# A change to a kernel

A Trainium2 kernel in Tile. Each change is traced through the code before it is run; then its result is given, and at the end why.

## The inputs

From the reference program:

~~~python
D_MODEL = 1024
BATCH = 1
SEQ = 256
DEPTH = 2
F32 = jnp.float32
CTX_LEN = 256
GRID_W = 64
N_EVEN = (DEPTH + 1) // 2
N_ODD = DEPTH // 2
N_MOD = 6
NORM_EPS = 1e-6
ML_HEADS = 4
ML_DH = 128
ML_W = ML_HEADS * ML_DH
ML_CHUNK = 64
AT_HEADS = 8
AT_KV = 2
AT_G = AT_HEADS // AT_KV
AT_DH = 64
AT_W = AT_HEADS * AT_DH
AT_KVW = AT_KV * AT_DH
Q_BLOCK = 128
ROPE_THETA = 10000.0
ROPE_NF = AT_DH // 4
EV_SPLITS = (ML_W, 2 * ML_W, 3 * ML_W, 4 * ML_W, 4 * ML_W + 4 * ML_HEADS,
             4 * ML_W + 4 * ML_HEADS + AT_W, 4 * ML_W + 4 * ML_HEADS + AT_W + AT_KVW)
EV_IN = 4 * ML_W + 4 * ML_HEADS + AT_W + 2 * AT_KVW
EV_MIX = ML_W + AT_W
S5_W = 512
S5_GSIZE = 16
S5_GROUPS = S5_W // S5_GSIZE
S5_N = 64
S5_CHUNK = 128
SSD_HEADS = 8
SSD_P = 64
SSD_W = SSD_HEADS * SSD_P
SSD_G = 2
SSD_N = 128
SSD_CONV = 3
SSD_CHUNK = 128
SSD_CONV_CH = SSD_W + 2 * SSD_G * SSD_N
OD_SPLITS = (S5_W, S5_W + SSD_W, S5_W + SSD_W + SSD_CONV_CH)
OD_MIX = S5_W + SSD_W
MOE_GROUPS = 4
~~~

The reference program's inputs, by name, type and shape:

~~~text
x: float32 [1, 256, 1024]
c: float32 [1, 1024]
ctx: float32 [1, 256, 1024]
c_ctx: float32 [1024]
ada_w: float32 [2, 1024, 6144]
ada_b: float32 [2, 6144]
norm_mix: float32 [2, 1024]
norm_ffn: float32 [2, 1024]
ev_w_in: float32 [1, 1024, 2832]
ev_w_out: float32 [1, 1024, 1024]
ml_gate_b: float32 [1, 16]
ml_norm: float32 [1, 512]
at_q_norm: float32 [1, 64]
at_k_norm: float32 [1, 64]
od_w_in: float32 [1, 1024, 2064]
od_w_out: float32 [1, 1024, 1024]
s5_a_re: float32 [1, 2, 32, 64]
s5_a_im: float32 [1, 2, 32, 64]
s5_log_dt: float32 [1, 2, 32]
s5_b_re: float32 [1, 2, 32, 64, 16]
s5_b_im: float32 [1, 2, 32, 64, 16]
s5_c_re: float32 [1, 2, 32, 16, 64]
s5_c_im: float32 [1, 2, 32, 16, 64]
s5_d: float32 [1, 512]
s5_glu_w: float32 [1, 512, 512]
s5_glu_b: float32 [1, 512]
ssd_conv_w: float32 [1, 3, 1024]
ssd_conv_b: float32 [1, 1024]
ssd_dt_bias: float32 [1, 2, 8]
ssd_a_log: float32 [1, 2, 8]
ssd_d: float32 [1, 8]
ssd_norm: float32 [1, 512]
moe_gr_w: float32 [2, 1024, 4]
moe_gr_b: float32 [2, 4]
moe_er_w: float32 [2, 1024, 16]
moe_er_b: float32 [2, 16]
moe_w_gate: float32 [2, 16, 1024, 512]
moe_w_up: float32 [2, 16, 1024, 512]
moe_w_down: float32 [2, 16, 512, 1024]
~~~

## The kernel

This version passes the check below. Parts that the changes do not touch are left out, as marked.

~~~python
import math
from itertools import chain, cycle
from contextlib import ExitStack, contextmanager
import concourse.bass as bass
import concourse.tile as tile
from concourse import mybir
from concourse._compat import with_exitstack
from concourse.bass import ds
F32 = mybir.dt.float32
F32R = mybir.dt.float32r
BF = mybir.dt.bfloat16
I32 = mybir.dt.int32
# ... lines 13 to 18 left out
D = 1024
KD = 8
T = 512
NT = 4
EPS = 1e-6
NEG = -1.0e30
class Net:
    def __init__(self, ctx, tc, a):
# ... lines 27 to 29 left out
        self.const = ctx.enter_context(tc.tile_pool(name="const", bufs=1))
# ... lines 31 to 46 left out
    def t(self, tag, shape, dt=F32):
        p, sb = next(x for x in reversed(self.pools) if tag in x[1])
        if isinstance(sb[tag], str):
            return self.t(sb[tag], shape, dt)
        if not isinstance(sb[tag], int):
            return self.t(next(sb[tag]), shape, dt)
        return p.tile(list(shape), dt, name=self.nm(tag), tag=tag, bufs=sb[tag])
    def skip(self, tag, n):
        for _ in range(n):
            self.t(tag, [128, 1])
    def ps(self, shape=(128, 512), tag="ps", dt=F32):
        if isinstance(self.npb[tag], str):
            tag = self.npb[tag]
        return self.pp.tile(list(shape), dt, name=self.nm("ps"), tag=tag, bufs=self.npb[tag])
# ... lines 61 to 68 left out
    def rsqrt(self, out, v, scale=1.0):
# ... lines 70 to 83 left out
    def setup(self):
# ... lines 85 to 92 left out
        self.ident = c.tile([128, 128], F32, name="ident")
        nc.vector.tensor_scalar(self.ident, jp, 0.0, None, op0=ALU.is_equal)
# ... lines 95 to 101 left out
    def x(self, i):
        return self.xs[i // 2][:, i % 2, :]
# ... lines 104 to 120 left out
    def ada_a(self, l):
# ... lines 122 to 139 left out
        sc = self.const.tile([128, 2, KD], F32, name=self.nm("sc"), tag="scc", bufs=2)
# ... lines 141 to 175 left out
        for _ in range(n):
# ... lines 177 to 215 left out
                p = self.ps(tag=("ps", "a", "b")[kp % 3])
# ... lines 217 to 232 left out
    def h1T(self, out, xT, sh, sc, chunked=False):
# ... lines 234 to 253 left out
class Even(Net):
# ... lines 255 to 295 left out
    def tra(self, p, hT, w, c0, t0=0):
        for k in range(KD):
            self.mm3(p, [z[:, k, c0:c0 + 128] for z in w], self.hk(hT, k, slice(t0, T)), k == 0, k == KD - 1)
    def attn_prep(self, ax, i, qT, kT, va):
        nc = self.nc
        ss = self.sm.tile([128, 10], F32, name=self.nm("qss"), tag="qss")
        for c0, h0, h1 in ((16, 0, 8), (528, 8, 10)):
# ... lines 303 to 311 left out
        for j, (c0, nh) in enumerate(((16, 8), (528, 2))):
            src = ax[:, c0:c0 + 64 * nh]
            dst = self.t("s2", [128, 512])[:, :64 * nh]
# ... lines 315 to 415 left out
    def mlstm(self, cols, nM, qT, kT, v1, hh):
# ... lines 417 to 419 left out
        for h in range(ML_H):
            W = []
# ... lines 422 to 443 left out
            for sb in range(4):
# ... lines 445 to 447 left out
                for d in range(2):
                    w, offs, _ = W[d]
# ... lines 450 to 452 left out
            for tb in range(4):
                pn = self.ps([128, 2, 129], "b")
                for d in range(2):
                    w, _, where = W[d]
# ... lines 457 to 514 left out
        for j, dst in enumerate((qT, kT)):
# ... lines 516 to 550 left out
    def out_proj0(self, mix):
# ... lines 552 to 554 left out
        ws = []
# ... lines 556 to 578 left out
                p = self.ps([128, 256], ("ps", "a")[c4 % 2])
# ... lines 580 to 589 left out
    def layer0(self):
        with self.phase("E", dict(ps=2, a=2, b=2, o=1, d=1), wh=2, wl=2), self.sub("Eh", hT=4), \
# ... lines 592 to 600 left out
            xT = [self.t("m8", [128, 4, T]) for _ in range(2)]
# ... lines 602 to 621 left out
NE = 16
BESIDE = (1, 1, 1, 1, 1, 1, 2, 2, 3, 3, 4, 4, 6, 5, 0, 0)
class Moe(Even):
# ... lines 625 to 650 left out
    def moe_prep(self, l, nt, conds, hold):
# ... lines 652 to 664 left out
        for c in conds[::-1]:
# ... lines 666 to 673 left out
            for v in (2, 1):
                self.after(nc.sync.dma_start(t[:, 2 - v, :], self.md[l][c:c + 1, v * D:(v + 1) * D].to_broadcast([128, D])), *hold)
            self.As[c] = t[:, 0, :], t[:, 1, :]
        self.lg = self.const.tile([128, nt, 20], F32, name=self.nm("lg"), tag="lg", bufs=1)
    def moe_norm(self, l, j, i, chunk, ss, last):
# ... lines 679 to 685 left out
        xT = self.t("s2", [128, 2, 128])
        for k in range(2):
            self.after(nc.tensor.transpose(q[:, k, :], x[:, chunk * 256 + k * 128:chunk * 256 + k * 128 + 128], self.ident), self.lastM)
        nc.vector.tensor_copy(xT, q)
        for k in range(2):
            kk = 2 * chunk + k
            nc.tensor.matmul(p, xT[:, k, :], self.rwA[c][:, kk, :], start=(kk == 0), stop=(kk == KD - 1))
        f = slice(chunk * 256, chunk * 256 + 256)
        if last and l:
# ... lines 695 to 699 left out
        nc.vector.tensor_scalar(v[:, 1:2], v[:, 0:1], 1.0 / D, EPS, op0=ALU.mult, op1=ALU.add)
# ... lines 701 to 703 left out
        h = self.t("s4", [128, D]) if l == 0 else self.hN[:, j, :]
        if last and l:
            for f in (slice(0, 512), slice(512, 1024)):
                nc.vector.scalar_tensor_tensor(h[:, f], h[:, f], r, self.As[c][1][:, f], op0=ALU.mult, op1=ALU.add)
        elif last:
            nc.scalar.activation(h, x, AF.Copy, scale=r)
# ... lines 710 to 716 left out
    def route(self, lg, nt):
# ... lines 718 to 733 left out
        w = self.const.tile([128, 2, nt], F32, name=self.nm("wj"), tag="wj", bufs=1)
# ... lines 735 to 761 left out
    def ranks(self, nt, V=True):
# ... lines 763 to 775 left out
    def slots(self, nt, C, rnd, tag=""):
        nc, sm = self.nc, self.sm
        p = self.ps([C, 32], "tr")
        for j in range(2):
            for i in range(nt):
                o = sm.tile([128, C], BF, name=self.nm("oh"), tag="ohs", bufs=3)
                nc.vector.tensor_scalar(o, self.slot[:, :C], self.rank[j][:, i:i + 1], float(-C * rnd), op0=ALU.subtract, op1=ALU.is_equal)
# ... lines 783 to 797 left out
    def expert_w(self, l, e, eng=None):
        nc, a = self.nc, self.a
        eng, self.lastD = iter(eng or [nc.sync] * 6), []
        gu = [[self.t("w", [128, 4, 512]) for _ in range(2)] for _ in range(2)]
        wd = [self.t("w", [128, 2, D]) for _ in range(2)]
        for h in range(2):
            for t, nm in zip(gu, ("moe_w_gate", "moe_w_up")):
                self.lastD.append(next(eng).dma_start(t[h], a[nm][l, ds(e, 1)].rearrange("o (p h k) f -> p (o h) k f", h=2, k=4)[:, h]))
        for h in range(2):
            self.lastD.append(next(eng).dma_start(wd[h], a["moe_w_down"][l, ds(e, 1)].rearrange("o (h p k) f -> (o h) p k f", h=2, k=2)[h]))
        return (lambda k: gu[0][k // 4][:, k % 4, :], lambda k: gu[1][k // 4][:, k % 4, :], lambda h, k: wd[h][:, k, :])
    def gather(self, gi, C):
        nc = self.nc
        xg = self.t("xg", [C, D])
        self.lastG = nc.gpsimd.indirect_dma_start(out=xg, out_offset=None, in_=self.h2d[:, :],
                                                  in_offset=bass.IndirectOffsetOnAxis(ap=gi, axis=0))
        xv = xg.rearrange("q (d b) -> q b d", b=KD)
        xT = self.t("xT", [128, KD, C])
        for q in range(2):
            p = self.ps([128, 4, C], "x")
            for k in range(4):
                nc.tensor.transpose(p[:, k, :], xv[:, 4 * q + k, :], self.ident[:C, :C])
            if q:
                nc.scalar.copy(xT[:, 4:8, :], p)
            else:
                nc.vector.tensor_copy(xT[:, 0:4, :], p)
        return xT
    def expert_up(self, xT, ws, C, tag="s2", ps="gu"):
        nc = self.nc
        wg, wu, _ = ws
        P = self.ps(tag=ps)
        Q = self.ps([128, 256], ps) if C > 64 else None
        for k in range(KD):
            for j in range(4):
                self.up = nc.tensor.matmul(P[32 * j:32 * j + 32, :], xT[:, k, 32 * (j % 2):32 * (j % 2) + 32], (wg, wu)[j // 2](k),
                                           start=(k == 0), stop=(k == KD - 1))
            for j in range(4 if C > 64 else 0):
                nc.tensor.matmul(Q[32 * j:32 * j + 32, :], xT[:, k, 64:96], (wg, wu)[j // 2](k)[:, (j % 2) * 256:(j % 2) * 256 + 256],
                                 start=(k == 0), stop=(k == KD - 1))
        act = []
        for p, n in ((P, 512), (Q, 256))[:1 + (C > 64)]:
# ... lines 839 to 843 left out
    def expert_down(self, act, ws, si, C):
        nc, wd = self.nc, ws[2]
        tr = self.ps([128, 384], "tr")
        n1 = 384 if C > 64 else 256
        for n in range(4):
            h, kk = divmod(n, 2)
            nc.tensor.transpose(tr[:, n * 64:n * 64 + 64], act[0][:, h * 256 + kk:(h + 1) * 256:2], self.ident[0:64, 0:64])
        for kk in range(2 if C > 64 else 0):
            nc.tensor.transpose(tr[:, 256 + kk * 64:320 + kk * 64], act[1][:, kk::2], self.ident[0:64, 0:64])
        aT = self.t("aT", [128, 384])
        nc.vector.tensor_copy(aT[:, :n1], tr[:, :n1])
        O = self.ps(tag="o")
        O2 = self.ps([128, 256], "o") if C > 64 else None
        for n in range(4):
            h, kk = divmod(n, 2)
            for j in range(4):
                hf, b = divmod(j, 2)
                nc.tensor.matmul(O[32 * j:32 * j + 32, :], aT[:, n * 64 + 32 * b:n * 64 + 32 * b + 32], wd(h, kk)[:, hf * 512:hf * 512 + 512],
                                 start=(n == 0), stop=(n == 3))
            o = 256 + kk * 64 + 32 * h
            for c in range(4 if C > 64 else 0):
                nc.tensor.matmul(O2[32 * c:32 * c + 32, :], aT[:, o:o + 32], wd(h, kk)[:, c * 256:c * 256 + 256],
                                 start=(n == 0), stop=(n == 3))
        y = self.t("y2", [128, 512])
        nc.scalar.copy(y, O)
# ... lines 869 to 880 left out
    def overflow(self, l, tiles, C, ci, g=None):
        nc, nt = self.nc, len(tiles)
# ... lines 883 to 885 left out
        with self.tc.If(cnt > C):
            self.to_dram(l, nt)
            gt = self.dr.tile([NE, R, C], I32, name=self.nm("gt"))
            st = self.dr.tile([NE, R, 128, nb], I32, name=self.nm("st"))
# ... lines 890 to 894 left out
            with self.tc.For_i(0, NE) as e:
                ws = self.expert_w(l, e)
# ... lines 897 to 900 left out
                for r in range(R):
                    xT = self.gather(gi[:, r:r + 1], C)
                    self.scats = []
                    self.expert_down(self.expert_up(xT, ws, C, "xg", "gu" if l else "o"), ws, [si[:, r, b:b + 1] for b in range(nb)], C)
            self.combine(tiles, l, g)
        self.yd, self.scats = yd, []
    def to_dram(self, l, nt):
        nc = self.nc
        self.yd = self.dr.tile([2 * nt * 128, D], F32, name=self.nm("yd"))
        z = self.t("xg", [128, D])
        nc.gpsimd.memset(z, 0.0)
        if l:
            self.ranks(nt)
            self.h2d = self.dr.tile([nt * 128, D], F32, name=self.nm("h2d"))
        for j in range(nt):
            if l:
                nc.sync.dma_start(self.h2d[j * 128:(j + 1) * 128, :], self.hN[:, j, :])
            for k in range(2):
                nc.sync.dma_start(self.yd[j * 256 + 128 * k:j * 256 + 128 * k + 128, :], z)
    def last_rows(self, nt, C):
        nc, e = self.nc, NE - 1
        w = self.sm.tile([128, 2, nt], F32, name=self.nm("wl"), tag="wl", bufs=1)
        for j in range(2):
            nc.vector.tensor_mul(w[:, j, :], self.wj[:, j, :], self.OH[j][:, :, e])
        nc.vector.tensor_add(w[:, 0, :], w[:, 0, :], w[:, 1, :])
        S = self.t("s2", [128, 512])
        p, pw = self.ps([C, nt, 128], "tr"), self.ps([C, 1], "x")
        for i in range(nt):
            o = S[:, i * 128:i * 128 + C]
# ... lines 930 to 941 stand in the diff
            h, kk = divmod(n, 2)
            nc.tensor.transpose(tr[:, n * 64:n * 64 + 64], act[0][:, h * 256 + kk:(h + 1) * 256:2], self.ident[0:64, 0:64])
        for kk in range(2):
            nc.tensor.transpose(tr[:, 256 + kk * 64:320 + kk * 64], act[1][:, kk::2], self.ident[0:64, 0:64])
# ... lines 946 to 960 stand in the diff
            nc, nt, C, l, beside = self.nc, NT, 96, 0, self.odd_tables()
            ws = {0: self.expert_w(l, 0)}
            self.wj, ci = self.route(self.lg, nt)
            self.ranks(nt)
            gi, si = self.slots(nt, C, 0)
            self.scats = []
            ws[1] = self.expert_w(l, 1, [nc.sync] * 3 + [nc.gpsimd] * 3)
            pre = self.lastD[3:]
            xT, gs = [], []
            for e in range(2):
                xT.append(self.gather(gi[:, e:e + 1], C))
                gs.append(self.lastG)
            for d in pre:
                self.after(d, gs[1])
            self.gathered = gs[1]
            act = None
            for e in range(NE):
                if e + 2 < NE:
                    with self.tc.high_priority(offset=200):
                        xT.append(self.gather(gi[:, e + 2:e + 3], C))
                if e not in ws:
                    ws[e] = self.expert_w(l, e)
                if e:
                    self.expert_down(act, ws[e - 1], [si[:, b, e - 1:e] for b in range(2)], C)
                act = self.expert_up(xT[e], ws[e], C)
                if e == 14:
                    dst, sc = self.last_rows(nt, C)
                for _ in range(BESIDE[e]):
                    next(beside, None)
            for _ in beside:
                pass
            self.s5_cad()
            self.overflow(l, range(nt), C, ci)
            ys = [self.t("w", [128, 2, D]) for _ in range(6)]
            ys = ys[:2] + ys[4:]
            for j in range(nt):
                self.load_y([ys[j][:, k] for k in range(2)], j)
# ... lines 998 to 1041 stand in the diff
        for k in range(2):
            self.nc.sync.dma_start(y[k], self.yd[j * 256:(j + 1) * 256, :].rearrange("(p j) f -> p j f", j=2)[:, k])
    def combine(self, tiles, l, g=None):
        nc, w = self.nc, self.wj
        for j, i in enumerate(tiles):
            y = [self.t("xg", [128, D]) for _ in range(2)]
            self.load_y(y, j)
            r = 0 if i < 2 else 1
            nc.scalar.activation(y[0], y[0], AF.Copy, scale=w[:, 0, j:j + 1])
            nc.vector.scalar_tensor_tensor(y[0], y[1], w[:, 1, j:j + 1], y[0], op0=ALU.mult, op1=ALU.add)
            if g is None:
                nc.sync.dma_start(y[1], self.gate(l, r))
            nc.gpsimd.tensor_mul(y[0], y[0], g[r] if g else y[1])
            nc.vector.tensor_add(self.x(i), self.x(i), y[0])
    def slot_cols(self, nt, w):
        nc, sm = self.nc, self.sm
        self.ranks(nt, False)
        p = self.ps([128, 2, 16], "o")
# ... lines 1060 to 1067 left out
        sc = sm.tile([128, 2, 16], F32, name=self.nm("scol"), tag="scol", bufs=1)
        nc.vector.tensor_copy(sc, p)
        return sc
    def pick(self, e0, nt):
# ... lines 1072 to 1078 left out
        xT = self.t("xT", [128, KD, 256])
        for kp in range(KD // 2):
# ... lines 1081 to 1086 left out
            o = xT[:, 2 * kp:2 * kp + 2, :]
# ... lines 1088 to 1091 left out
        return [xT[:, :, 64 * i:64 * i + 64] for i in range(4)]
    def expert_tr(self, act):
        nc = self.nc
        tr = self.ps([128, 256], "o")
        for n in range(4):
            h, kk = divmod(n, 2)
            self.after(nc.tensor.transpose(tr[:, n * 64:n * 64 + 64], act[0][:, h * 256 + kk:(h + 1) * 256:2], self.ident[0:64, 0:64]), self.up)
        aT = self.t("aT", [128, 256])
        nc.vector.tensor_copy(aT, tr)
        return aT
    def expert_out(self, aT, ws, e, sc):
        nc, wd = self.nc, ws[2]
        dst = self.t("D", [128, 256], F32R)
        nc.vector.tensor_scalar(dst, self.trow, sc[:, 0, e:e + 1], None, op0=ALU.is_equal)
        O = self.ps(tag="o")
        for n in range(4):
            h, kk = divmod(n, 2)
            for j in range(4):
                hf, b = divmod(j, 2)
                nc.tensor.matmul(O[32 * j:32 * j + 32, :], aT[:, n * 64 + 32 * b:n * 64 + 32 * b + 32], wd(h, kk)[:, hf * 512:hf * 512 + 512],
                                 start=(n == 0), stop=(n == 3))
        y = [self.t(t, [128, 512], F32R) for t in ("yh", "yl")]
        nc.scalar.activation(y[0], O, AF.Copy, scale=sc[:, 1, e:e + 1])
        nc.vector.scalar_tensor_tensor(y[1], O, sc[:, 1, e:e + 1], y[0].bitcast(F32), op0=ALU.mult, op1=ALU.subtract)
        return y, dst
    def expert_sum(self, r, acc, first, last):
        y, dst = r
        for j in range(len(acc)):
            for z in range(2):
                for hf in range(2):
                    h = slice(64 * hf, 64 * hf + 64)
                    self.nc.tensor.matmul(acc[j][hf], dst[h, j * 128:(j + 1) * 128], y[z][h, :], start=(first and z == 0), stop=(last and z == 1))
    def moe1(self, out):
        nc, nt, C = self.nc, 2, 64
        self.yd = None
        with self.phase("M1", dict(gu=2, x=1, o=1, acc=4, tr="o"), wb=2), self.sub("M1h", hs=2), self.sub("M1e", we=2), \
                self.sub("M1d", xT=2, S=2, s2=3, aT=2, yh=2, yl=2, D=2, tr=1, y2="yh", xg="w", cy="w"), self.sub("M1w", wd=2), \
                self.sub("M1a", wa=6), self.sub("M1c", wc=4, w=cycle(["wc"] * 4 + ["wa"] * 6 + ["wb"] * 2 + ["we"] * 2 + ["wd"] * 2)):
            with self.tc.high_priority(offset=2000):
                ws = {0: self.expert_w(1, 0, [nc.gpsimd] * 4 + [nc.sync] * 2)}
# ... lines 1132 to 1135 left out
            self.hs = [self.t("hs", [128, nt, D], F32R) for _ in range(2)]
            for j in range(nt):
                for f in (slice(0, 512), slice(512, 1024)):
                    nc.scalar.copy(self.hs[0][:, j, f], self.hN[:, j, f])
                    nc.gpsimd.tensor_sub(self.hs[1][:, j, f], self.hN[:, j, f], self.hs[0][:, j, f].bitcast(F32))
            self.wj, ci = self.route(self.lg, nt)
            xT = self.pick(0, nt)
            sc = self.slot_cols(nt, self.wj)
            acc = [[self.ps(tag="acc") for _ in range(2)] for _ in range(nt)]
            act, res = None, []
            for e in range(NE + 2):
                if e < NE:
                    if e % 4 == 2 and e + 2 < NE:
                        xT += self.pick(e + 2, nt)
                    if e not in ws:
                        ws[e] = self.expert_w(1, e)
                    if e == NE - 1:
                        g = self.t("w", [128, D])
                        nc.sync.dma_start(g, self.md[1][1:2, 3 * D:4 * D].to_broadcast([128, D]))
                prev = act
                if e < NE - 1:
                    act = self.expert_up(xT[e], ws[e], C)
                if 0 < e <= NE:
                    aT = self.expert_tr(prev)
                if e > 1:
                    self.expert_sum(res.pop(0), acc, e == 2, e == NE + 1)
                if 0 < e <= NE:
                    res.append(self.expert_out(aT, ws[e - 1], e - 1, sc))
                if e == NE - 1:
                    act = self.expert_up(xT[e], ws[e], C)
            self.overflow(1, (2, 3), C, ci, {1: g})
            for j in range(nt):
                for hf in range(2):
                    f = slice(512 * hf, 512 * hf + 512)
                    t = self.t("s2", [128, 512])
                    nc.vector.tensor_mul(t, acc[j][hf], g[:, f])
                    x = self.x(2 + j)[:, f]
                    (nc.gpsimd if hf else nc.vector).tensor_add(x, x, t)
# ... lines 1174 to 1178 left out
class Odd(Moe):
    def sm_t(self, shape, tag, dt=F32, bufs=1):
        return self.sm.tile(list(shape), dt, name=self.nm(tag), tag=tag, bufs=bufs)
    def exp_acc(self, out, x):
# ... lines 1183 to 1187 left out
        nc.vector.tensor_scalar(t[1], t[1], 12582912.0, None, op0=ALU.subtract)
# ... lines 1189 to 1209 left out
    def sincos(self, s, c, th):
        nc, sh = self.nc, list(th.shape)
        k, r, q = (self.sm_t(sh, f"sc{i}") for i in range(3))
        nc.vector.tensor_scalar(k, th, 1.0 / (2 * PI), 12582912.0, op0=ALU.mult, op1=ALU.add)
        nc.vector.tensor_scalar(k, k, 12582912.0, None, op0=ALU.subtract)
# ... lines 1215 to 1251 left out
    def s5_params(self):
        nc, raw, br, ld = self.nc, self.raw, self.br, self.ld
        p = self.ps([128, 2, 32], "tr")
        for j in range(2):
            nc.tensor.transpose(p[:, j, :], raw[:, j, :], self.ident[:32, :32])
# ... lines 1257 to 1309 left out
    def s5_v(self, d):
        V = [self.t("v", [128, 16, 8, 16]) for _ in range(2)]
# ... lines 1312 to 1321 left out
    def s5_min(self, V, tags):
        nc, mi = self.nc, []
        for r in range(2):
            m = self.t(tags[r], [128, 16, 128])
            for q in range(4):
                p = self.ps(tag="gu")
                for j in range(4):
                    nc.tensor.transpose(p[:, j * 128:(j + 1) * 128], V[r][:, 4 * q + j].rearrange("p s c -> p (s c)"), self.ident)
                nc.scalar.copy(m[:, 4 * q:4 * q + 4, :].rearrange("p h n -> p (h n)"), p)
                yield
# ... lines 1332 to 1338 left out
    def s5_c(self, j):
        nc = self.nc
        p = self.ps([128, 4, 128], "tr")
        for q in range(4):
            self.after(nc.tensor.transpose(p[:, q, :], self.cr[:, j, q], self.ident), self.up)
        nc.scalar.mul(self.ct[:, j].rearrange("p d h c -> p (d h c)"), p.rearrange("p q f -> p (q f)"), (1.0, -1.0)[j])
    def s5_ca(self, d, r, tags, eng):
        ca, t = self.t(tags[0], [128, 16, 8, 16]), None
        n = len(eng)
        for k, e in enumerate(eng):
            h = slice(16 * k // n, 16 * (k + 1) // n)
            sh = [128, 16 // n, 8, 16]
            b = [self.pw[:, 1:9, j, d * 16:(d + 1) * 16].rearrange("p e h -> p h e")[:, h, :, None].to_broadcast(sh) for j in range(2)]
            c = [self.ct[:, j, d, h, None, :].to_broadcast(sh) for j in range(2)]
            t = self.t(tags[1], sh)
            e.tensor_mul(ca[:, h], c[r], b[0])
            e.tensor_mul(t, c[1 - r], b[1])
            (e.tensor_sub if r else e.tensor_add)(ca[:, h], ca[:, h], t)
            yield
        self.cas.append((self.cad[2 * d + r], ca.rearrange("p h e c -> p (h e c)")))
    def s5_cad(self):
        for o, i in self.cas:
            self.nc.sync.dma_start(o, i)
        self.cas = []
    def s5_intra(self, tb):
# ... lines 1364 to 1367 left out
        for x in range(4):
            for gp in range(2):
                p = self.ps([128, 240], "ps")
                h = slice(gp * 64, gp * 64 + 64)
# ... lines 1372 to 1389 left out
                yield
# ... lines 1391 to 1394 left out
        yield
    def s5_out(self, d, tag):
        ca = [self.t(tag, [128, 16, 8, 16]) for _ in range(2)]
        for r in range(2):
            self.nc.sync.dma_start(ca[r].rearrange("p h e c -> p (h e c)"), self.cad[2 * d + r])
        return ca
    def s5_skew(self):
        mt = [self.t(tag, [128, 4, 4, 128]) for tag in ("E", "LL")]
        for g in range(2):
            for s in range(8):
                self.nc.sync.dma_start(mt[g][16 * s:16 * s + 16], self.ed[:, 4 * g:4 * g + 4, :, (7 - s) * 16:(7 - s) * 16 + 128])
        return mt
    def od_w(self, c0):
        w = self.t("w", [128, KD, 128])
        self.nc.sync.dma_start(w, self.a["od_w_in"][0].rearrange("(p k) f -> p k f", k=KD)[:, :, c0:c0 + 128])
        hi, lo = (self.t(t, [128, KD, 128], F32R) for t in ("wh", "wl"))
        self.split(hi, lo, w, self.nc.gpsimd)
        return hi, lo
    def tok(self, hT, k, t0=0):
        return [h[k // 4][:, k % 4, :].rearrange("q (s c) -> q c s", s=8)[:, t0 // 8:, :] for h in hT]
    def trc(self, p, hT, w, t0=0):
        for k in range(KD):
# ... lines 1417 to 1423 stand in the diff
        for hf in range(2):
            w = w if hf == 0 else self.u_w(1)
            for sp in range(4):
# ... lines 1427 to 1432 stand in the diff
                    if j:
                        nc.scalar.copy(o, i)
                    else:
                        nc.vector.tensor_copy(o, i)
            for q in range(2):
                p = self.ps([128, 8, 64], "b")
                for j in range(8):
                    nc.tensor.transpose(p[:, j, :], u2[hf][:, 8 * q + j].rearrange("p s c -> p (s c)"), self.ident[:64, :64])
                o = U[:, 16 * hf + 8 * q:16 * hf + 8 * q + 8, :]
                self.lastU = nc.scalar.copy(o, p) if q else nc.vector.tensor_copy(o, p)
        return U
    def s5_x(self, d, mi, U, xs):
        nc = self.nc
        for r in range(2):
            for q in range(2):
                p = self.ps([128, 8, 64], ("a", "b")[q])
                for j in range(8):
                    gh = 8 * q + j
                    for gp in range(2):
                        self.after(nc.tensor.matmul(p[gp * 64:gp * 64 + 64, j, :], mi[r][:, gh, gp * 64:gp * 64 + 64],
                                                    U[:, 16 * gp + gh, :], start=True, stop=True), self.lastU)
# ... lines 1454 to 1461 left out
    def s5_scan(self, xs):
        nc, x = self.nc, xs.rearrange("p d r j h -> p (d r) j h")
        def step(l, a, b, n, tag):
            t = self.t(tag, [128, 2, 4, n, 16])
            for f in range(2) if n > 1 else (slice(0, 2),):
# ... lines 1467 to 1472 left out
        for l in range(5):
            w = 2 << l
            for c in range(0, SEGS, 4 * w):
                n = min(4, SEGS // w)
                step(l, x[:, :, c + w // 2 - 1:c + n * w:w], x[:, :, c + w - 1:c + n * w:w], n, "s2" if n > 1 else "sct")
# ... lines 1478 to 1483 left out
    def s5_y(self, U, xs, tb):
        nc = self.nc
        pg = self.pg = [self.ps(tag="a") for _ in range(2)]
        for n in range(5):
            for x in range(4):
                for gp in range(2):
                    h = slice(gp * 64, gp * 64 + 64)
                    for q in range(4):
                        gh = 4 * x + q
                        if n == 4:
                            lhs, rhs = U[:, 16 * gp + gh, 32:64], tb[2][gp][:, x, q, :]
                        else:
                            d, r = divmod(n, 2)
# ... lines 1497 to 1503 left out
                if x % 2:
                    yield
    def s5_gelu(self):
        nc, pg = self.nc, self.pg
        g2 = self.t("xsT", [128, 2, 1024])
# ... lines 1509 to 1513 left out
        for hf in range(2):
            p = self.ps(tag="b")
            for t in range(4):
                nc.tensor.transpose(p[:, t * 128:(t + 1) * 128], gl[:, 4 * hf + t].rearrange("p g x c -> p (g x c)"), self.ident)
            o = gT[:, :, 4 * hf:4 * hf + 4, :].rearrange("p q t k -> p t q k")
            i = p.rearrange("p (t q k) -> p t q k", t=4, q=4)
            if hf:
# ... lines 1521 to 1538 left out
    def s5_glu(self, gT, w, mix):
        nc, (wp, bc) = self.nc, w
        for r in range(4):
# ... lines 1542 to 1544 left out
            s = self.t("s2", [128, 256])
            nc.scalar.activation(s, p, AF.Sigmoid, bias=bc[:, r:r + 1])
            nc.vector.tensor_mul(mix[:, r, :].rearrange("p (k t) -> p t k", t=8), s.rearrange("p (t k) -> p t k", t=8), gT[:, r])
    def ssd_consts(self):
        nc, a = self.nc, self.a
        cr = self.t("cy", [4, D])
# ... lines 1551 to 1554 left out
        yield
        p = self.ps([128, 8, 4], "tr")
        for b in range(8):
            self.after(nc.tensor.transpose(p[:, b, :], cr[:, b * 128:(b + 1) * 128], self.ident[:4, :4]), self.up)
# ... lines 1559 to 1563 left out
    def ssd_loads(self):
# ... lines 1565 to 1574 left out
        nc.vector.tensor_reduce(idq, self.ident.rearrange("p (q z c) -> p c q z", q=4, z=2)[:, :, :, 0], axis=AX.X, op=ALU.add)
        self.dk = dk, idq
    def conv(self, hT, blk, out, t0=0):
# ... lines 1578 to 1580 left out
        self.trc(p, hT, self.od_w(1024 + 128 * blk), t0)
        t = self.t("s2", [128, 512])[:, :n]
        nc.scalar.activation(t, p, AF.Identity, bias=self.cw[:, blk, 3:4], scale=self.cw[:, blk, 1:2])
# ... lines 1584 to 1587 left out
    def ssd_dt(self, hT, R):
# ... lines 1589 to 1591 left out
        wd = self.t("wh", [128, KD, 128], F32R)
        nc.gpsimd.memset(wd.bitcast(F32), 0.0)
        nc.scalar.copy(wd[:, :, 0:128], wd.bitcast(F32))
        self.split(wd[:, :, 0:16], wd[:, :, 16:32], wr)
        p = self.ps()
        for k in range(KD):
            for z in range(2):
                nc.tensor.matmul(p, wd[:, k, :], self.tok(hT, k)[z], start=(k == 0 and z == 0), stop=(k == KD - 1 and z == 1))
        dr = self.t("s2", [32, 512])
        nc.vector.tensor_copy(dr, p[0:32, :])
        p = self.ps([128, NT, 2, 16], "o")
        for i in range(NT):
            nc.tensor.transpose(p[:, i].rearrange("p j e -> p (j e)"), dr[:, i * 128:(i + 1) * 128], self.ident[:32, :32])
# ... lines 1605 to 1609 left out
        nc.vector.scalar_tensor_tensor(e, mn, 2.0, dt, op0=ALU.mult, op1=ALU.subtract)
# ... lines 1611 to 1633 left out
        for i in range(2):
            nc.tensor.transpose(p[:, i * 128:(i + 1) * 128], acs[:, 2 + i, :], self.ident)
        ar = self.t("s2", [16, 256])
# ... lines 1637 to 1639 left out
        R["ab"] = [self.t(tag, [128, 16, 128]) for tag in ("v", "acsb")]
# ... lines 1641 to 1656 left out
    def ssd_in(self, hT, R):
        nc = self.nc
        xsT = self.t("xsT", [128, 4, T])
        R["xs"] = xs = self.t("v", [128, NT, 512])
        for b in range(4):
            self.conv(hT, b, xsT[:, b, :])
        for i in range(NT):
            p = self.ps(tag=("a", "b")[i % 2])
            for b in range(4):
                nc.tensor.transpose(p[:, b * 128:(b + 1) * 128], xsT[:, b, i * 128:(i + 1) * 128], self.ident)
# ... lines 1667 to 1672 left out
        for g in range(2):
            self.conv(hT, 4 + g, BT[:, g, :])
        nz = self.t("nz", [128, 2, 1024])
        R["B"] = Bn = nz[:, 0, :].rearrange("p (i f) -> p i f", i=NT)
        for i in range(0, NT, 2):
            p = self.ps([128, 2, 2, 128], "a")
            for ii in range(2):
                for g in range(2):
                    nc.tensor.transpose(p[:, ii, g, :], BT[:, g, (i + ii) * 128:(i + ii + 1) * 128], self.ident)
            nc.scalar.copy(Bn[:, i:i + 2, :], p.rearrange("p i g n -> p i (g n)"))
        for g in range(2):
            self.conv(hT, 6 + g, CT[:, g, :], 256)
# ... lines 1685 to 1690 left out
        for b in range(4):
            p = self.ps([128, 256])
            self.trc(p, hT, self.od_w(512 + 128 * b), 256)
            nc.scalar.activation(zT[:, b, :], p, AF.Silu)
        for i in range(2):
            p = self.ps(tag="a")
            for b in range(4):
                nc.tensor.transpose(p[:, b * 128:(b + 1) * 128], zT[:, b, i * 128:(i + 1) * 128], self.ident)
            nc.scalar.copy(z[:, i, :], p)
    def ssd(self, R, mix):
# ... lines 1701 to 1703 left out
        sts = self.t("xsT", [128, 2, 2, 512])
        for d in range(2):
            order = (0, 1, 2) if d == 0 else (1, 0, 3)
            st = sts[:, d]
            for n, i in enumerate(order):
                xw = self.t("s2", [128, 512])
# ... lines 1710 to 1718 left out
                else:
                    q = st[:, 0, :]
                    t = self.t("s2", [128, 512])
# ... lines 1722 to 1725 left out
            yield
        ss = self.sm_t([128, 2], "sss", bufs=1)
        ys = []
        for i in range(2):
# ... lines 1730 to 1739 left out
            y = self.t("s2", [128, 512])
# ... lines 1741 to 1743 left out
            ys.append(y)
            yield
        for i, y in enumerate(ys):
            for d in range(2):
# ... lines 1748 to 1751 left out
                t = self.t("s2", [128, 512])
# ... lines 1753 to 1755 left out
            yield
        for i, y in enumerate(ys):
            nc.vector.tensor_mul(y, y, R["z"][:, i, :])
            scr = self.t("s2", [128, 512])
# ... lines 1760 to 1763 left out
        for i, y in enumerate(ys):
            nc.vector.scalar_tensor_tensor(y, y, r[:, i:i + 1], self.sng, op0=ALU.mult, op1=ALU.mult)
            p = self.ps()
            for k in range(4):
                self.lastS = nc.tensor.transpose(p[:, k * 128:(k + 1) * 128], y[:, k * 128:(k + 1) * 128], self.ident)
            nc.scalar.copy(mix[:, :, i * 128:(i + 1) * 128], p.rearrange("p (k t) -> p k t", k=4))
            yield
# ... lines 1771 to 1780 left out
    def odd_tables(self):
        self.odd_loads()
        yield
        for j in range(2):
            self.s5_c_loads(j)
            yield
        self.s5_params()
        yield
        ssd_consts = self.ssd_consts()
        next(ssd_consts)
        yield
        for j in range(2):
            self.s5_c(j)
            yield
        next(ssd_consts, None)
        yield
        self.sV = []
        for d in range(2):
            self.sV.append(self.s5_v(d))
            yield
        self.mi = []
        for d in range(2):
            yield from self.s5_min(self.sV[d], ("v" if d else "LL", "v"))
# ... lines 1804 to 1806 left out
        for r in range(2):
            yield from self.s5_ca(0, r, (("v", "xsT")[r], "raw"), [self.nc.vector] * 4)
    def layer1(self):
        nc = self.nc
        with self.phase("O", dict(ps=3, a=2, b=2, o=1), s2=5, s4=2, nz=1, scr=1, acsb=1, m8="nz"), \
                self.sub("O9", xs=1, oc=1, sct=2):
            for tag in ("nz", "acsb"):
                self.skip(tag, 1)
            xT = self.t("xs", [128, KD, T])
            with self.sub("O0"):
                xT = [xT[:, 0:4], xT[:, 4:8]]
                self.xnT(xT, True)
            with self.sub("OA", hT=4, w=2, zT="s4"):
                with self.sub("O1", wh=2, wl=1):
                    hT = self.h1_tiles()
                    w = self.u_w(0)
                    self.h1T(hT, xT, *self.shsc[1], True)
# ... lines 1824 to 1830 stand in the diff
                    self.ssd_dt(hT, R)
                    for d in range(2):
                        self.s5_x(d, self.mi[d], U, xs[:, d])
                    self.s5_scan(xs)
                    self.ssd_in(hT, R)
                    tb = [self.s5_out(0, "v")]
            with self.sub("OC", ca=2, wp=1, E=1, sk="s2"):
                tb.append(self.s5_out(1, "ca"))
                gw = self.glu_w()
                mix = self.t("acsb", [128, KD, 256])
                mix5, mixS = mix[:, 0:4], mix[:, 4:8]
                steps = dict(S=self.ssd(R, mixS), I=self.s5_intra(tb), Y=self.s5_y(U, xs, tb))
                for step in STEPS:
                    next(steps[step], None)
                wo = self.out_w1()
                self.s5_glu(self.s5_gelu(), gw, mix5)
                self.out_proj1((mix5, mixS), wo)
    def out_w1(self):
        nc, wo = self.nc, self.a["od_w_out"][0]
        ws = []
        for c in range(4):
            w, f = self.t("v", [128, KD, 256]), slice(256 * c, 256 * c + 256)
# ... lines 1853 to 1855 left out
            ws.append(w)
        return ws
    def out_proj1(self, mix, ws):
        def mm(p, i, c4):
            for k in range(KD):
                o = self.nc.tensor.matmul(p, mix[k // 4][:, k % 4, i * 128 - 256:i * 128 - 128], ws[c4][:, k, :], start=(k == 0), stop=(k == KD - 1))
# ... lines 1862 to 1864 left out
def trunk_kernel(ctx: ExitStack, tc: tile.TileContext, a, out):
# ... lines 1866 to 1869 left out
    with net.sub("bg", bc=1, pw=1, lam=1, cw=1, aneg=1), net.sub("bv", v=4, LL=1, xsT=1):
# ... lines 1871 to 1879 left out
def kernel(**inputs):
# ... lines 1881 to 1889 left out
    out = nc.dram_tensor("out_0_dram", (1, 256, D), F32, kind="ExternalOutput").ap()
# ... lines 1891 to 1894 left out
~~~

## The check

Each version is built for the chip and then run in the instruction-level simulator with its race detector on. The run must end, and the outputs must be finite and agree with the reference within bounds. A version can fail by a data race, a semaphore race, a deadlock, NaN or inf, wrong values, a read of memory that it has not written, or a refusal by the build. The simulator fills memory that was never written with NaN and refuses most reads of bytes that still belong to an earlier tile. Tile gives a tile its slot at its first write; tiles of one tag take their slots in the order in which the code first writes them, while other ready work may be reordered; a deadlock over slots is found when the kernel is built.

## Change 1, to the kernel above

~~~diff
--- before.py
+++ after.py
@@ -930,12 +930,12 @@
             nc.vector.tensor_scalar(o, self.slot[:, :C], self.R1[:, i, e:e + 1], None, op0=ALU.is_equal)
             nc.tensor.transpose(p[:, i, :], o, self.ident)
             nc.tensor.matmul(pw, o, w[:, 0, i:i + 1], start=(i == 0), stop=(i == nt - 1))
-        dst = self.t("dst", [C, nt * 128], F32R)
+        dst = self.t("dst", [C, nt * 128])
         nc.scalar.copy(dst, p.rearrange("c i t -> c (i t)"))
         sc = self.sm.tile([C, 1], F32, name=self.nm("wls"), tag="wls", bufs=1)
         nc.vector.tensor_copy(sc, pw)
         return dst, sc
-    def last_down(self, act, wd, C, sc):
+    def last_down(self, act, wd, C):
         nc = self.nc
         tr = self.ps([128, 384], "tr")
         for n in range(4):
@@ -946,15 +946,11 @@
         aT = self.t("aT", [128, 4, C])
         nc.vector.tensor_copy(aT[:, :, 0:64], tr[:, 0:256].rearrange("p (n s) -> p n s", n=4))
         nc.vector.tensor_copy(aT[:, :, 64:96].rearrange("p (h k) s -> p h k s", h=2), tr[:, 256:384].rearrange("p (k h s) -> p h k s", k=2, h=2))
-        y = self.t("w", [C, 2, D], F32R)
-        y = [y[:, z, :] for z in range(2)]
         for hf in range(2):
-            O, f = self.ps([C, 512], "o"), slice(512 * hf, 512 * hf + 512)
+            O = self.ps([C, 512], "o")
             for n in range(4):
-                nc.tensor.matmul(O, aT[:, n, :], wd(*divmod(n, 2))[:, f], start=(n == 0), stop=(n == 3))
-            nc.scalar.activation(y[0][:, f], O, AF.Copy, scale=sc)
-            nc.vector.scalar_tensor_tensor(y[1][:, f], O, sc, y[0][:, f].bitcast(F32), op0=ALU.mult, op1=ALU.subtract)
-        return y
+                nc.tensor.matmul(O, aT[:, n, :], wd(*divmod(n, 2))[:, 512 * hf:512 * hf + 512], start=(n == 0), stop=(n == 3))
+            yield O
     def moe0(self):
         with self.phase("M0", dict(x=1, gu=4, tr=1, o=2, ps="gu"), xg=3, xT=2, s2=4, aT=2, y2=2, y1=2, raw=1, dst="raw", cy="xsT"), \
                 self.sub("M0b", wb=5), self.sub("M0a", wa=5, w=chain(["wa"] * 5 + ["v"] * 4, cycle(["wb"] * 5 + ["wa"] * 5))):
@@ -998,44 +994,24 @@
             g = self.t("w", [128, 2, D])
             for r in range(2):
                 nc.sync.dma_start(g[:, r, :], self.gate(l, r))
-            W = [self.t("xg", [128, nt, 128]) for _ in range(2)]
-            for i in range(nt):
-                for j in range(2):
-                    nc.scalar.activation(W[j][:, i], self.ident, AF.Copy, scale=self.wj[:, j, i:i + 1])
-            h0, h1 = slice(0, 512), slice(512, 1024)
-            P = {}
-            def last(i, p, f, start, stop):
-                for z in range(2):
-                    nc.tensor.matmul(p, dst[:, i * 128:(i + 1) * 128], y15[z][:, f], start=(start and z == 0), stop=(stop and z == 1))
-            P[0] = self.ps(tag="gu")
-            for k in range(2):
-                nc.tensor.matmul(P[0], W[k][:, 0, :], ys[0][:, k, h0], start=(k == 0), stop=False)
-            y15 = self.last_down(act, ws[NE - 1][2], C, sc)
+            yg, halves = self.t("w", [C, 2, D]), [slice(512 * hf, 512 * hf + 512) for hf in range(2)]
             for i in range(nt):
                 y, w = ys[i], self.wj[:, :, i:i + 1]
-                nc.scalar.activation(y[:, 0, h1], y[:, 0, h1], AF.Copy, scale=w[:, 0])
-                nc.vector.scalar_tensor_tensor(y[:, 0, h1], y[:, 1, h1], w[:, 1], y[:, 0, h1], op0=ALU.mult, op1=ALU.add)
+                nc.scalar.activation(y[:, 0], y[:, 0], AF.Copy, scale=w[:, 0])
+                for f, e in zip(halves, (nc.vector, nc.gpsimd)):
+                    z, x = y[:, 0, f], self.x(i)[:, f]
+                    nc.vector.scalar_tensor_tensor(z, y[:, 1, f], w[:, 1], z, op0=ALU.mult, op1=ALU.add)
+                    nc.gpsimd.tensor_mul(z, z, g[:, i // 2, f])
+                    e.tensor_add(x, x, z)
+                if i == 1:
+                    for f, O in zip(halves, self.last_down(act, ws[NE - 1][2], C)):
+                        for r in range(2):
+                            nc.vector.scalar_tensor_tensor(yg[:, r, f], O, sc, g[:C, r, f], op0=ALU.mult, op1=ALU.mult)
             for i in range(nt):
-                x, r, q = self.x(i), i // 2, self.ps(tag="gu")
-                if i:
-                    P[i] = self.ps(tag="gu")
-                last(i, P[i], h0, i > 0, i == 0)
-                last(i, q, h1, True, True)
-                if i:
-                    for k in range(2):
-                        nc.tensor.matmul(P[i], W[k][:, i, :], ys[i][:, k, h0], start=False, stop=(k == 1))
-                e = nc.gpsimd if i + 1 < nt else nc.vector
-                t = self.t("s2", [128, 512])
-                nc.vector.tensor_add(t, ys[i][:, 0, h1], q)
-                e.tensor_mul(t, t, g[:, r, h1])
-                e.tensor_add(x[:, h1], x[:, h1], t)
-                t = self.t("s2", [128, 512])
-                nc.vector.tensor_mul(t, P[i], g[:, r, h0])
-                nc.vector.tensor_add(x[:, h0], x[:, h0], t)
-            self.skip("v", 3)
-            for _ in chain(self.s5_ca(1, 0, ("v", "y2"), [nc.vector] * 4), self.s5_ca(1, 1, ("xsT", "xT"), [nc.gpsimd] * 4)):
-                pass
-            self.s5_cad()
+                for f in halves:
+                    p, x = self.ps(tag="gu"), self.x(i)[:, f]
+                    nc.tensor.matmul(p, dst[:, i * 128:(i + 1) * 128], yg[:, i // 2, f], start=True, stop=True)
+                    nc.vector.tensor_add(x, x, p)
     def gate(self, l, r):
         return self.md[l][r:r + 1, 3 * D:4 * D].to_broadcast([128, D])
     def load_y(self, y, j):
@@ -1417,7 +1393,7 @@
             self.mm3(p, [z[:, k, :] for z in w], self.tok(hT, k, t0), k == 0, k == KD - 1)
     def u_w(self, hf):
         return self.in_w(self.a["od_w_in"][0], 256 * hf, 256 * hf + 256, self.nc.gpsimd, ("acsb", "wl")[hf])
-    def s5_u(self, hT, w):
+    def s5_u(self, hT, w, beside):
         nc = self.nc
         u2 = [self.t(tag, [64, 16, 8, 16]) for tag in ("xsT", "nz")]
         U = self.const.tile([128, 32, 64], F32, name="U", tag="x", bufs=2)
@@ -1427,6 +1403,7 @@
                 p = self.ps([128, 256])
                 for k in range(KD):
                     self.mm3(p, self.hk(hT, k, slice(128 * sp, 128 * sp + 128)), [z[:, k, :] for z in w], k == 0, k == KD - 1)
+                next(beside, None)
                 for j in range(2):
                     o = u2[hf][:, :, 2 * sp + j, :]
                     i = p[64 * j:64 * j + 64, :].rearrange("p (g c) -> p g c", c=16)
@@ -1824,7 +1801,10 @@
                     self.odd_consts()
                     self.ssd_loads()
                     xs = self.t("xs", [128, 2, 2, 2 * SEGS, 16])
-                    U = self.s5_u(hT, w)
+                    self.skip("v", 3)
+                    ca = chain(*(self.s5_ca(1, r, (("v", "acsb")[r], "s2"), [(nc.vector, nc.gpsimd)[r]] * 4) for r in range(2)))
+                    U = self.s5_u(hT, w, ca)
+                    self.s5_cad()
                     self.skip("v", 3)
                 with self.sub("O2", wh=3, wl=3):
                     R = {}
~~~

### Trace

1. The diff, hunk by hunk.
   - `last_rows`: `dst` changes from F32R to F32, tag "dst" (alias of "raw"), shape [96, 512].
   - `last_down`: loses `sc` and its F32R "w" tile, becomes a generator and yields two PSUM tiles of tag "o", [96, 512].
   - `moe0` tail: the `W` tiles and the mixed PSUM groups go. A new `yg` of tag "w", [96, 2, 1024], comes in. Gate and weight are applied on Vector and GpSimd, then eight single matmuls go into "gu". The two `s5_ca(1, r, ...)` generators, `skip("v", 3)` and the second `s5_cad()` leave.
   - `s5_u`: takes `beside` and calls `next(beside, None)` once per `sp`.
   - `layer1`: `skip("v", 3)`, a chain `ca` of `s5_ca(1, 0, ("v","s2"), vector x4)` and `s5_ca(1, 1, ("acsb","s2"), gpsimd x4)`, then `s5_cad()`.

2. `dst` and `yg` dtypes. `nc.tensor.matmul(p, dst[:, i * 128:(i + 1) * 128], yg[:, i // 2, f], start=True, stop=True)` takes F32 on both sides, contracts 96 partitions, and writes [128, 512] F32, which is 2048 bytes or one bank. Each group is one matmul with start, so no bits from an earlier group matter. This closes.

3. "w" rotation in `moe0`. The chain hands out 5 "wa" and 4 "v", then cycles wb0-4, wa0-4. Sixteen experts take 96 tiles, so 87 fall in the cycle, ending before position 7. Expert 15 has cycle indices 81..86: gate/up on positions 1-4 (wb), down weights on 5 and 6 (wa). The visible `expert_w` of `overflow` takes six more (positions 7, 8, 9, 0, 1, 2). `ys` takes 3..8, and `ys[:2] + ys[4:]` drops 5 and 6. `g` takes 9, and `yg` takes 0, whose former holder is an overflow tile. Can `yg` block on something that waits for it? Its earlier holders are finished before it, and the removed `y` of `last_down` stood at the same position. No cycle.

4. The new tail by hand. i = 0: `y[:, 0]` is scaled on Scalar, then for each half Vector adds the second row times `w[:, 1]`, GpSimd multiplies by `g[:, 0, f]`, and x is added. i = 1 is the same; then `zip(halves, self.last_down(...))` pulls hf = 0 and hf = 1. The generator is left suspended after its second yield, and no statement stands after that yield within the loop. For each O, Vector writes `yg[:, 0, f]` and `yg[:, 1, f]` as O·sc·gate. O is the only PSUM input; sc is a [96, 1] pointer. i = 3 uses `g[:, 1]` and `yg[:, 1]`. GpSimd touches only SBUF. The algebra equals gate times (weighted rows plus row of expert 15). This closes.

5. Moved `s5_ca`: does the "acsb" tile collide with `u_w(0)`, which takes tag "acsb" (bufs 1)? Numbers of calls: `for hf in range(2)` times `for sp in range(4)`, with one `next(beside, None)` after each matmul group.
   - hf 0, sp 0..3: calls 1-4 run k = 0..3 of r = 0, writing the "v" tile.
   - hf 1, sp 0: call 5 resumes after the fourth yield of r = 0, runs `self.cas.append(...)` with `self.cad[2]`, then starts r = 1 and takes "acsb" for the first time.
   The four groups of hf 0 are traced before that write, and hf 1 works from `self.u_w(1)` with tag "wl". The slot can pass without a cycle.

6. Does the chain finish? Continuing: call 6 runs k = 1 of r = 1, call 7 runs k = 2, and call 8 (hf 1, sp 3) runs k = 3 and stops at its `yield`. In `s5_ca` the statement `self.cas.append((self.cad[2 * d + r], ca.rearrange(...)))` stands after the loop. It needs a ninth resume for r = 1. With r = 0, the chain's move to the next generator supplied that resume; with r = 1 nothing does.

7. Is there another resume? The `s5_u` hunk adds a single call, inside the `sp` loop, and its unprinted neighbours predate the parameter `beside`, so they cannot name it. In `layer1` the next lines are `U = self.s5_u(hT, w, ca)` and `self.s5_cad()`. No `for _ in ca: pass` follows. The removed code did drain: `for _ in chain(...): pass`. The odd tables are likewise drained by `for _ in beside: pass`, so `cad[0]` and `cad[1]` are queued.

8. What `s5_cad()` does now: `self.cas` holds one pair, `(self.cad[2], v tile)`. One DMA goes out, and the list is cleared. `self.cad[3]` gets no write anywhere in the printed code. Later `tb.append(self.s5_out(1, "ca"))` issues, for r = 1, `dma_start(ca[1]..., self.cad[3])`. That reads DRAM no instruction has written. `s5_y` then uses `tb[1][1]` as a matmul operand for d = 1, so the bytes reach the output path.

9. How it shows. Whether `cad` is four tiles or one tensor is in left-out lines. As a tile without a writer, the read has nothing behind it; as one tensor, the simulator's fill is NaN and arrives with this DMA. Either way the first wrong event is the read of unwritten memory in `s5_out(1, ...)`.

10. Remaining places. "v" count: skip 3, one tile, skip 3, as before in total, and the three `mi` tiles in "v" keep their places for `s5_x`. The "s2" temporaries are [128, 4, 8, 16], 2 KiB, inside the usual tile of that tag. The "acsb" tile is 8 KiB, equal to the `R["ab"]` tile of the same tag. The home of `self.ct`, now read in phase O, is in left-out lines and stays open. `self.pw` sits in the outer "bg" sub and lives on.

11. Weighing. The slot rotation, the reordered `moe0` tail and the PSUM groups close. The certain fault is the missing ninth resume: 8 calls against 8 yields leave the last `append` unrun, `cad[3]` unwritten, and `s5_out` reading it on every schedule. The forecast is a failure by a read of never-written memory, with NaN as the nearest other form of the same fault.

Verdict before the run: it reads memory that it has not written, or goes out of bounds (chance of passing: 3 in 100).

### Result

The version produced NaN or inf.

~~~text
NonfiniteError: cad_6485 has 262144 nan elements, 100%
~~~

## Trying a fix

Steps 6 to 8 found this fault. The 262144 NaN elements, 100% in the message for `cad_6485`, are 128 × 16·8·16, one table: likely `self.cad[3]`. The repair can resume `ca` once more before `s5_cad()`; draining it in `layer1` does so whatever the call count.

~~~diff
--- before.py
+++ after.py
@@ -1805,4 +1805,6 @@
                     ca = chain(*(self.s5_ca(1, r, (("v", "acsb")[r], "s2"), [(nc.vector, nc.gpsimd)[r]] * 4) for r in range(2)))
                     U = self.s5_u(hT, w, ca)
+                    for _ in ca:
+                        pass
                     self.s5_cad()
                     self.skip("v", 3)
~~~

The ninth resume runs the last `append`, so `s5_cad()` stores both pairs and `s5_out(1, "ca")` reads written bytes. All arithmetic of both generators was already issued by call 8, so only one DMA is new; the next "acsb" tile must wait for it, and it precedes that tile. The remaining risk is a wrong value or race that the NaN hid, such as in the rewritten `moe0` tail, which traced clean. Chance of passing: 88 in 100.

The patched version passed the check.

The run confirms that one more resume, followed by the store, is enough: the patched version passed, though it was not run on a chip. The patch cures the fault and keeps the move, since the eight calls inside `s5_u` still issue the arithmetic where they did. Draining `beside` at the end of `s5_u` would serve as well. The allocation of `cad` is in left-out lines, but the patch adds only the store to `self.cad[3]` and the report is gone with it, which bears out that the NaN elements read from `cad_6485` were those of `self.cad[3]`.

## Why change 1 failed

A Python generator runs the statements after its last `yield` only when it is resumed once more; that `self.cas.append(...)` stands there is read from the code of `s5_ca`. Before the change the loop `for _ in chain(...): pass` ran both generators to their end, so both tables were queued before `self.s5_cad()`. A chip would be harmed too: `s5_out(1, "ca")` would load whatever bytes lie in that DRAM, and `s5_y`, in lines that are left out, most likely takes them as a matmul operand through `tb[1][1]` (not run).

The trace in hindsight. The cause was right, but the outcome was ranked wrongly. Step 6 decided it by its count of calls against yields; steps 7 and 8 carried it to `cad[3]`. Step 9 is right that the first wrong event is the read of unwritten memory. Step 11's "The forecast is a failure by a read of never-written memory" and the verdict are false about the report: the check reported NaN, the form that step 11 named second. Step 1's "Gate and weight are applied on Vector and GpSimd" is false for the first weight, which `nc.scalar.activation` applies, as step 4 says. Steps 8, 9 and 10 rested partly on left-out lines; in step 8 that is the use of `tb[1][1]` in `s5_y`. The message says nothing about the home of `self.ct`; the patched version reads it in the same place and passed.

To carry over. When generator work is moved beside another loop and the old draining loop goes, count resumes against yields plus one wherever a statement, here the append that queues a store, follows the last yield.
